# A change to a kernel

A Trainium2 kernel in raw Bass. Each change is traced through the code before it is run; then its result is given, and at the end why.

## The inputs

From the reference program:

~~~python
D_MODEL = 1024
BATCH = 1
SEQ = 1024
DEPTH = 1
DN_HEADS = 8
DN_HEAD_DIM = 64
DN_WIDTH = DN_HEADS * DN_HEAD_DIM
DN_CONV = 3
DN_CHUNK = 64
ATT_GROUPS = ((128, 1), (512, 4), (2048, 16))
N_GROUPS = 3
ATT_HEADS_PER_GROUP = 8
ATT_HEAD_DIM = 64
ATT_HEADS = N_GROUPS * ATT_HEADS_PER_GROUP
ATT_WIDTH = ATT_HEADS * ATT_HEAD_DIM
ATT_OUT_WIDTH = ATT_HEADS_PER_GROUP * ATT_HEAD_DIM
ATT_BLOCK = 64
ALIBI_MAX = 8.0
D_FF = 2816
FFN_CONV = 3
IN_PROJ_SIZES = (3 * DN_WIDTH, DN_WIDTH, 2 * DN_HEADS, 2 * DN_HEADS,
                 ATT_WIDTH, ATT_WIDTH, ATT_WIDTH, D_MODEL, D_MODEL)
D_IN_PROJ = 3 * DN_WIDTH + DN_WIDTH + 4 * DN_HEADS + 3 * ATT_WIDTH + 2 * D_MODEL
EPS = 1e-6
NEG_INF = -1e30
PLE_DIM = 256
NORM_EPS = 1e-6
S5_WIDTH = 512
S5_GROUP = 16
S5_GROUPS = S5_WIDTH // S5_GROUP
S5_STATE = 64
S5_DT_MIN = 1e-3
S5_DT_MAX = 1e-1
LRU_WIDTH = 1280
LRU_HEADS = 10
LRU_HEAD_DIM = LRU_WIDTH // LRU_HEADS
LRU_C = 8.0
CONV_WIDTH = 4
_drawn_inputs = setup_inputs
def setup_inputs(seed=0):
    out = dict(first_inputs(seed))
    for name, value in second_inputs(seed + 1).items():
        if name != "x":
            out[name + "_2"] = value
    return out
def setup_inputs(seed=0):
    import zlib
    import numpy as np
    out = dict(_drawn_inputs(seed))
    spreads = {}
    factors = {'attn_q_norm_w': 8.0,
     'attn_k_norm_w': 8.0,
     's5_a_re_2': 200.0,
     'lru_b_a_2': 50.268,
     'lru_b_x_2': 30.011,
     's5_a_im_2': 36.632,
     's5_log_dt_2': 39.192,
     's5_b_re_2': 49.44,
     's5_b_im_2': 50.256,
     's5_c_re_2': 50.496,
     's5_c_im_2': 49.784}
    for name, (base, spread) in spreads.items():
        noise = np.random.default_rng([zlib.crc32(name.encode()), seed]).standard_normal(out[name].shape)
        drawn = base * np.exp(spread * noise) if base else spread * noise
        out[name] = __import__('jax').numpy.asarray(drawn.astype(out[name].dtype))
    for name, factor in factors.items():
        out[name] = (out[name] * factor).astype(out[name].dtype)
    return out
~~~

## The kernel

This version passes the check below. Parts that the changes do not touch are left out, as marked.

~~~python
from contextlib import ExitStack
import numpy as np
import concourse.bass as bass
from concourse import mybir
F32 = mybir.dt.float32
F32R = mybir.dt.float32r
ALU = mybir.AluOpType
ACT = mybir.ActivationFunctionType
AXX = mybir.AxisListType.X
ds = bass.ds
P = 128
T = 1024
H = T // 2
# ... lines 14 to 19 left out
NT = 8
FT = 22
KB = 1024
DENSE = [
# ... lines 24 to 26 left out
    ("attnout", 4, [4, 4]),
# ... lines 28 to 68 left out
def last_block(name):
    n = 0
    for other, count, tiles in DENSE:
        n += count * len(tiles)
        if other == name:
            return n
# ... lines 75 to 126 left out
def program(nc, a, out):
    with ExitStack() as ctx:
# ... lines 129 to 131 left out
        def once(name):
            first.append(nc.alloc_semaphore(name))
            return first[-1]
        slab = ctx.enter_context(nc.sbuf_tensor("slab", [P, 207 * KB // 4], F32))
        base = nc.lookup_mloc(slab).addr
        def at(name, kb, shape, dt=F32):
            assert kb * KB + int(np.prod(shape[1:])) * 4 <= 207 * KB, name
            return nc.alloc_sbuf_tensor_at(name, shape, dt, offset=base + int(kb * KB))
# ... lines 140 to 155 left out
        IDENT, ONES, BLK = con("ident"), con("ones"), con("blk")
        DP = [ctx.enter_context(nc.psum_tensor(f"DP{i}", [P, T], F32)) for i in range(2)]
        B45 = ctx.enter_context(nc.psum_tensor("B45", [P, T], F32))
        B67 = ctx.enter_context(nc.psum_tensor("B67", [P, T], F32))
# ... lines 160 to 162 left out
        mm_done = sem("mm_done")
# ... lines 164 to 211 left out
        def product(pe, b, hi, lo, tiles=None, within=None):
            pe.wait_ge(w_split, b.n + 1)
            pe.wait_ge(psum_free[b.slot], b.loads - 1)
            for k in range(b.kt):
# ... lines 216 to 219 left out
                for w, x, one, end in ((WH, hi, k == 0, False), (WH, lo, False, False),
                                       (WL, hi, False, k == b.kt - 1)):
                    for half in range(2):
                        mm = pe.matmul(DP[b.slot][:, half * H:half * H + H], w[b.slot][:, k, :],
                                       x[:, k, half * H:half * H + H], start=one, stop=end)
            mm.then_inc(mm_done, 1)
        part_ready = sem("part_ready")
        part_read = sem("part_read")
        def product_into(pe, b, dst, k0, kt, hi, lo):
            for k in range(kt):
                for w, x, one, end in ((WH, hi, k == 0, False), (WH, lo, False, False),
                                       (WL, hi, False, k == kt - 1)):
                    for half in range(2):
                        mm = pe.matmul(dst[:, half * H:half * H + H], w[b.slot][:, k0 + k, :],
                                       x[:, k, half * H:half * H + H], start=one, stop=end)
            return mm
# ... lines 236 to 253 left out
        SQ = [at(f"SQ{i}", S0 + 4 * i, [P, T]) for i in range(2)]
# ... lines 255 to 273 left out
        def norm_pe(pe, c):
            for k in range(KD):
                pe.wait_ge(sq_ready, c.nt + k + 1)
                for half in range(2):
                    mm = pe.matmul(B67[:, half * H:half * H + H], ONES, SQ[k % 2][:, half * H:half * H + H],
                                   start=(k == 0), stop=(k == KD - 1))
                mm.then_inc(sq_used, 1)
# ... lines 281 to 300 left out
        VZ = at("VZ", S0 + 16, [P, 10, 2, P])
        SS = [at(f"SS{i}", S0 + 26 + 2 * i, [P, 2, 256]) for i in range(2)]
        PP = [at(f"PP{i}", S0 + 30 + 2 * i, [P, 2, 256]) for i in range(2)]
        PTS = [at(f"PTS{i}", S0 + 34 + 2 * i, [P, 4, P]) for i in range(2)]
# ... lines 305 to 310 left out
        BANK = [x[:, i * H:i * H + H] for x in (DP[0], DP[1], B45, B67) for i in range(2)]
        SPS, PTP, PVP, SUMS = BANK[4:6], BANK[6], BANK[7][:, 0:P], BANK[7][:, 256:256 + 4 * NT]
        bias_in = once("bias_in")
        rkb_ready, qa_ready, kraw_ready, vr_ready, asq_ready, sums_done, art_ready, rkt_ready, spread_ready, kz_done = (
            once(n) for n in ("rkb_ready", "qa_ready", "kraw_ready", "vr_ready", "asq_ready", "sums_done", "art_ready",
                              "rkt_ready", "spread_ready", "kz_done"))
        vt_ready, vn_ready, sb_ready = once("vt_ready"), once("vn_ready"), once("sb_ready")
        s_ready, s_read, mx_ready, nm_ready, p_ready, pt_ready, pt_evac, pv_ready, pv_evac = (once(n) for n in (
# ... lines 319 to 350 left out
        SEL = at("SEL", S0 + 44, [8, NPAIR, P])
# ... lines 352 to 354 left out
        sel_in = once("sel_in")
        st_t, st_evac, st_step, st_sub, st_exp, st_w = (once(n) for n in (
            "st_t", "st_evac", "st_step", "st_sub", "st_exp", "st_w"))
        wb_ready, wb_used, og_sum, gb_done = (once(n) for n in (
# ... lines 359 to 361 left out
        PAIRS = [B45, B67]
        def attn_pe(pe):
# ... lines 364 to 384 left out
            def values(i, t):
# ... lines 386 to 394 left out
                for h in range(2):
                    for c, (v, _) in enumerate(chunks):
                        n = h * len(chunks) + c
                        mm = pe.matmul(PVP, VZ[:, v, h, :], PTS[t % 2][:, n, :], start=(n == 0),
                                       stop=(n == 2 * len(chunks) - 1))
                mm.then_inc(pv_ready, 1)
# ... lines 401 to 405 left out
            def square_sums(i, pos):
# ... lines 407 to 410 left out
                for t in range(NT):
                    o = 16 * pos + 2 * t
                    sq = ASQ[:, P * t:P * t + P] if pos else att_tokens(i % NG, t)(ASQ[:, :])
                    mm = pe.matmul(SUMS[:, o:o + 2], sq, BLK[:, 0:P:64], start=True, stop=True)
                mm.then_inc(sums_done, 1)
# ... lines 416 to 458 left out
            def spread_w(n):
# ... lines 460 to 466 left out
                for half in range(2):
                    mm = pe.matmul(PAIRS[n % 2][:, half * H:half * H + H], SEL[:, p, :],
                                   STM[g][:, half * H:half * H + H], start=True, stop=True)
                mm.then_inc(wb_ready, 1)
# ... lines 471 to 484 left out
        def attn_act(act):
# ... lines 486 to 511 left out
            def spread_v(i):
# ... lines 513 to 516 left out
                for h in range(2):
                    o = slice(64 * h, 64 * h + 64)
# ... lines 519 to 534 left out
            def take_k(i):
# ... lines 536 to 539 left out
                for h in range(2):
                    r = slice(64 * h, 64 * h + 64)
# ... lines 542 to 611 left out
        def attn_dve(dve):
# ... lines 613 to 647 left out
            def scale_k(i):
                b = att_block(i, 1)
                dve.wait_ge(spread_ready, i + 1)
                for h in range(2):
                    r = slice(64 * h, 64 * h + 64)
# ... lines 653 to 722 left out
                        pool_sums(pool, p)
        def pool_sums(pool, p):
            for g in (1, 2):
                pool.wait_ge(wb_used, NG * p + g + 1)
                if g == 2:
                    pool.wait_ge(og_sum, 2 * p + 1)
                pool.tensor_tensor(OG[0][:, p, :], OG[0][:, p, :], OG[g][:, p, :], ALU.add).then_inc(og_sum, 1)
        SG = [at(f"SG{i}", S0 + 4 * i, [P, T]) for i in range(2)]
        sg_ready, sg_used, mx_done = sem("sg_ready"), sem("sg_used"), sem("mx_done")
        def mix_pe(pe, name):
            with pe.Fori(0, 8) as m:
                product(pe, Block(name, m, 0), XH, XL)
                product(pe, Block(name, m, 1), YH, YL)
        def mix_act(act, name, done):
            with act.Fori(0, 8) as m:
                b = Block(name, m, 0)
                act.wait_ge(mm_done, b.n + 1)
                act.wait_ge(sg_used, m + done)
                act.activation(SG[0][:, :], DP[b.slot][:, :], ACT.Sigmoid).then_inc(sg_ready, 1)
                act.wait_ge(sg_ready, m + (done + 1))
                act.sem_inc(psum_free[b.slot], 1)
        def mix_dve(dve, name, done, add, first):
            with dve.Fori(0, 8) as m:
                b = Block(name, m, 1)
                dve.wait_ge(mm_done, b.n + 1)
                dve.wait_ge(sg_ready, m + (done + 1))
                o = MX[:, ds(m, 1), :].rearrange("p a n -> p (a n)")
                if add:
                    dve.tensor_tensor(SG[1][:, :], SG[0][:, :], DP[b.slot][:, :], ALU.mult).then_inc(sg_used, 1)
                    dve.wait_ge(sg_used, m + (done + 1))
                    dve.tensor_tensor(o, o, SG[1][:, :], ALU.add).then_inc(mx_done, 1)
                else:
                    dve.tensor_tensor(o, SG[0][:, :], DP[b.slot][:, :], ALU.mult).then_inc(sg_used, 1)
                    dve.wait_ge(sg_used, m + (done + 1))
# ... lines 757 to 763 stand in the diff
        XX = [[at(f"XX{v}{e}", 120 + 4 * v + 2 * e, [P, 2, 2, P]) for e in range(2)] for v in range(2)]
        YY = [[at(f"YY{v}{e}", S0 + 38 + 4 * v + 2 * e, [P, 2, 2, P]) for e in range(2)] for v in range(2)]
        CM, SB = at("CM", S0, [P, 6, 2, 64]), at("SB", S0 + 3, [P, 2, P])
        CUM, ABN = at("CUM", S0 + 4, [P, 5, 2, NT, 8]), at("ABN", S0 + 6.5, [P, NT, 48])
        RB = [at(f"RB{e}", S0 + 8 + 2 * e, [P, 2, 2, P]) for e in range(2)]
        PM = [at(f"PM{e}", S0 + 12 + e, [P, 2, 2, 64]) for e in range(2)]
        TMP, V1, V2, OQ = (at(n, S0 + 14 + i, [P, 2, 2, 64]) for i, n in enumerate(("TMP", "V1", "V2", "OQ")))
        KN = at("KN", S0 + 18, [P, NT, P])
        VB = at("VB", S0 + 22, [P, 2, NT, P])
        OD, OSQ = at("OD", S0 + 30, [P, NT, P]), at("OSQ", S0 + 34, [P, NT, P])
        PSC = at("PSC", S0 + 46, [P, 3, 2, NT, 2])
        RK = [at(f"RK{i}", S0 + 46.375 + 0.125 * i, [P, 2, NT, 2]) for i in range(2)]
        EGT = at("EGT", S0 + 46.625, [P, 2 * NT, NPAIR])
        SS16 = at("SS16", S0 + 46.875, [P, 2 * NT])
        VT, CVT = at("VT", 116, [P, T]), at("CVT", 124, [P, T])
        DSQ = at("DSQ", S0 + 38, [P, T])
        mx_dram = nc.dram_tensor("mx_dram", [P, KD, T], F32, kind="Internal").ap()
        AB = at("AB", 96, [48, T])
        AB1, AB2 = at("AB1", 100, [16, T]), at("AB2", 104, [16, T])
        NEA = at("NEA", 108, [16, 1])
        PT_X, PT_U, PT_E = BANK[0:2], BANK[2:4], BANK[4:6]
        PT_V, PT_S = BANK[6], BANK[7]
        cm_in, mx_out = once("cm_in"), once("mx_out")
        mx_in = [once(f"mx_in{i}") for i in range(4)]
        ab_set, ab_act, ab_dve, abt, abn_ready, cum_ps, cum_act, cum_dve = (once(n) for n in (
# ... lines 789 to 796 stand in the diff
        lp_ready, lpm_ready, lxt_ready, lx_ready, lu_ready, ly_ready = ([once(f"{n}{e}") for e in range(2)] for n in (
            "lp_ready", "lpm_ready", "lxt_ready", "lx_ready", "lu_ready", "ly_ready"))
        ks_ready, qs_ready, tmp_ready, oq_ready, v_ps, v1_ready, v2_ready, ds_ready, qkv_ready, st_ready, oqs_ready, \
            o_done = (once(n) for n in ("ks_ready", "qs_ready", "tmp_ready", "oq_ready", "v_ps", "v1_ready", "v2_ready",
                                        "ds_ready", "qkv_ready", "st_ready", "oqs_ready", "o_done"))
        o_sq, o_red, o_w, o_root, o_scale, o_norm, o_turned, oa_done = (once(n) for n in (
            "o_sq", "o_red", "o_w", "o_root", "o_scale", "o_norm", "o_turned", "oa_done"))
        NL = 6
        NGRP = NPAIR * NT
        def grp(n):
            return n // NT, n % NT, n % 2, n // 2 % 2
        def chunk(s, d):
            return 7 - s if d else s
        def toks(s, d):
            return slice(P * chunk(s, d), P * chunk(s, d) + P)
        def updates(n):
            return n // NT * 7 + n % NT
        def twice(v):
            return v.rearrange("p (a k) -> p a k", a=1).broadcast_to([P, 2, P])
        def part(x, l, t):
            return x.rearrange("p (m t b) -> p t m b", t=2, b=2 << l)[:, t]
        def halves(y, l):
            b = 2 << l
# ... lines 820 to 825 stand in the diff
            sp.wait_ge(gb_done, m + 1)
            sp.dma_start(mx_dram[:, m, :], GB[m][:, :]).then_inc(mx_out, 16)
        def mx_fill(sp):
            sp.wait_ge(mx_out, 128)
            sp.wait_ge(qkv_ready, NGRP - 2)
            sp.dma_start(MX[:, 0:2, :], mx_dram[:, 0:2, :]).then_inc(mx_in[0], 16)
            for e in range(2):
                sp.wait_ge(lu_ready[e], 16 * NL)
            sp.dma_start(MX[:, 4:6, :], mx_dram[:, 4:6, :]).then_inc(mx_in[2], 16)
            sp.dma_start(MX[:, 6:8, :], mx_dram[:, 6:8, :]).then_inc(mx_in[3], 16)
            sp.wait_ge(qkv_ready, NGRP)
            sp.dma_start(MX[:, 2:4, :], mx_dram[:, 2:4, :]).then_inc(mx_in[1], 16)
        def out_block(m):
            return Block("attnout", m // 2, m % 2)
        def attnout_pe(pe):
            def ab_turn(k):
                if k == 2:
                    pe.wait_ge(ab_act, 5)
                    pe.wait_ge(ab_dve, 2)
                    for c in range(NT):
                        tr = pe.transpose(B45[:, 48 * c:48 * c + 48], AB[:, P * c:P * c + P], IDENT[0:48, 0:48])
                    tr.then_inc(abt, 1)
            def cum_sums(k):
                if k == 2:
                    pe.wait_ge(abn_ready, 1)
                    for kind in range(2):
                        for d in range(2):
                            o = H + (2 * kind + d) * 64
                            mm = pe.matmul(B45[:, o:o + 64].rearrange("p (c h) -> p c h", h=8),
                                           con("ones") if kind else con("tri", d, P), ABN[:, :, 8 * d:8 * d + 8],
                                           start=True, stop=True)
                    mm.then_inc(cum_ps, 1)
            for m in range(8):
                product(pe, out_block(m), YHB, YL, None if m else lambda k: ((yh_ready, k + 1), (yl_ready, k + 1)),
                        within={3: ab_turn, 5: cum_sums}.get(m))
# ... lines 861 to 871 left out
        def attnout_dve(dve):
            dve.wait_ge(og_sum, 2 * NPAIR)
            dve.memset(AB[:, :], 0.0).then_inc(ab_set, 1)
            for m in range(8):
# ... lines 876 to 886 left out
                if m == 5:
# ... lines 888 to 894 left out
                    for h in range(2):
                        r = slice(64 * h, 64 * h + 64)
                        dve.tensor_copy(EGT[r, :, :], CUM[r, 3].rearrange("p d c (q h) -> p h (d c) q", h=2)[:, h]
                                        ).then_inc(cum_dve, 1)
        def delta_pe(pe):
            def scan1(n):
# ... lines 901 to 903 left out
                else:
                    pe.wait_ge(st_zero, p + 1)
                    pe.wait_ge(vb_ready, p + 1)
                for d in range(2):
                    mm = pe.matmul(PT_S[:, P * d:P * d + P], KQ[:, 0, toks(s, d)], SB[:, d, :], start=True, stop=True)
                mm.then_inc(ks_ready, 1)
                if n:
                    pe.wait_ge(o_done, n)
                for d in range(2):
                    mm = pe.matmul(PT_V[:, P * d:P * d + P], KQ[:, 1, toks(s, d)], SB[:, d, :], start=True, stop=True)
                mm.then_inc(qs_ready, 1)
            def scan2(n):
                p, s, e, v = grp(n)
                pe.wait_ge(ly_ready[e], NL * (n // 2 + 1))
                pe.wait_ge(tmp_ready, n + 1)
                pe.wait_ge(oq_ready, n + 1)
                for d in range(2):
                    for h in range(2):
                        o = 256 + P * d + 64 * h
                        mm = pe.matmul(PT_V[:, o:o + 64], YY[v][e][:, d, h, :], TMP[:, d, h, :], start=True, stop=True)
                mm.then_inc(v_ps, 1)
            def scan3(n):
                p, s, e, v = grp(n)
                if s < 7:
                    pe.wait_ge(v2_ready, updates(n) + 1)
                    for d in range(2):
                        mm = pe.matmul(PT_S[:, 256 + P * d:256 + P * d + P], KN[:, chunk(s, d), :],
                                       V2[:, d].rearrange("p h n -> p (h n)"), start=True, stop=True)
                    mm.then_inc(ds_ready, 1)
                pe.wait_ge(v1_ready, n + 1)
                for d in range(2):
                    for h in range(2):
                        o = P * d + 64 * h
                        mm = pe.matmul(PT_V[:, o:o + 64], DQ[v][e][:, d, h, 1, :], V1[:, d, h, :], start=True, stop=True)
                mm.then_inc(qkv_ready, 1)
            def spread_g(n):
                p, s, e, v = grp(n)
                pe.wait_ge(rb_ready, n + 1)
                if n >= 2:
                    pe.wait_ge(y0_ready, n - 1)
                else:
                    pe.wait_ge(cum_dve, 4)
                for d in range(2):
                    mm = pe.matmul(PT_E[e][:, 256 * d:256 * d + 256], ONES, RB[e][:, d].rearrange("p h n -> p (h n)"),
                                   start=True, stop=True)
                mm.then_inc(r_ready, 1)
# ... lines 950 to 968 stand in the diff
                        tr = pe.transpose(PT_E[e][:, o:o + P], DQ[v][e][:, d, h, 0, :], IDENT)
                tr.then_inc(a_turned, 1)
            def turn_x0(n):
                p, s, e, v = grp(n)
                pe.wait_ge(x0_ready, n + 1)
                for d in range(2):
                    for h in range(2):
                        o = P * (2 * d + h)
                        tr = pe.transpose(PT_E[e][:, o:o + P], XX[v][e][:, d, h, :], IDENT)
                tr.then_inc(x_turned, 1)
            def times_a(n, l):
                p, s, e, v = grp(n)
                if l == 0:
                    pe.wait_ge(y0_ready, n + 1)
                if n // 2 * NL + l:
                    pe.wait_ge(ly_ready[e], n // 2 * NL + l)
                for d in range(2):
                    for h in range(2):
                        o = 64 * (2 * d + h)
                        mm = pe.matmul(PT_U[e][:, o:o + 64].rearrange("p (m b) -> p m b", b=2 << l),
                                       AA[v][e][:, d, h, :], part(YY[v][e][:, d, h, :], l, 1 - d), start=True, stop=True)
                mm.then_inc(lp_ready[e], 1)
            def turn_y(n, l):
                p, s, e, v = grp(n)
                if n // 2 * 5 + l > 1:
                    pe.wait_ge(lx_ready[e], n // 2 * 5 + l - 1)
                for d in range(2):
                    for h in range(2):
                        o = P * (2 * d + h)
                        tr = pe.transpose(PT_X[e][:, o:o + P], YY[v][e][:, d, h, :], IDENT)
                tr.then_inc(lxt_ready[e], 1)
            def times_x(n, l):
                p, s, e, v = grp(n)
                pe.wait_ge(lpm_ready[e], n // 2 * NL + l + 1)
                if l:
                    pe.wait_ge(lx_ready[e], n // 2 * 5 + l)
                for d in range(2):
                    for h in range(2):
                        o = 256 + 64 * (2 * d + h)
                        mm = pe.matmul(PT_U[e][:, o:o + 64], XX[v][e][:, d, h, :], PM[e][:, d, h, :],
                                       start=True, stop=True)
                mm.then_inc(lu_ready[e], 1)
# ... lines 1011 to 1017 left out
            def square_sums(p, i):
                pe.wait_ge(dsq_ready, 2 * p + i + 1)
                pe.wait_ge(kn_ready, p + 1)
                if i:
                    pe.wait_ge(rt_ready, 2 * p + 1)
                for c in range(NT):
                    o = 16 * i + 2 * c
                    mm = pe.matmul(PT_S[:, o:o + 2], DSQ[:, P * c:P * c + P], BLK[:, 0:P:64], start=True, stop=True)
                mm.then_inc(ss_ready, 1)
            def scans_first(p):
                a, b = NT * p - 2, NT * p - 1
                def hook(k):
                    if p and k == 1:
                        scan1(a)
                    if p < NPAIR and k == 2:
                        spread_g(NT * p)
                    if p and k == 3:
                        scan2(a)
                    if p < NPAIR and k == 4:
                        spread_g(NT * p + 1)
                    if p and k == 5:
                        scan3(a)
                    if p and k == 7:
                        scan1(b)
                return hook
            def scans_last(p):
                b = NT * p - 1
                def hook(k):
                    if p and k == 1:
                        scan2(b)
                    if p and k == 3:
                        scan3(b)
                    if k == 6:
                        pe.wait_ge(cv_silu, 3 * p + 1)
                        if p:
                            pe.wait_ge(o_done, NT * p)
                        for c in range(NT):
                            tr = pe.transpose(B67[:, P * c:P * c + P], KQ[:, 0, P * c:P * c + P], IDENT)
                        tr.then_inc(k_turned, 1)
                return hook
            def during_v(p):
                def hook(k):
                    if k == 1:
                        square_sums(p, 0)
                    if k == 5:
                        gram(NT * p, 0)
                        gram(NT * p + 1, 0)
                    if k == 7:
                        square_sums(p, 1)
                return hook
            def during_z(p):
                def hook(k):
                    if p and k == 0:
                        turn_o(p - 1)
                    if k == 2:
                        gram(NT * p, 1)
                        gram(NT * p + 1, 1)
                    if k == 4:
                        turn_a(NT * p)
                    if k == 5:
                        turn_a(NT * p + 1)
                    if k == 7:
                        pe.wait_ge(cv_silu, 3 * p + 3)
                        if p:
                            pe.wait_ge(oa_done, p)
                        else:
                            pe.wait_ge(rt_ready, 2)
                        for c in range(NT):
                            tr = pe.transpose(B67[:, P * c:P * c + P], VT[:, P * c:P * c + P], IDENT)
                        tr.then_inc(v_turned, 1)
                return hook
            def between(p, m, q):
                if m:
                    a = NT * p + 2 * m - 2
                    if q == 0:
                        scan1(a)
                    if q == 1:
                        scan2(a)
                    if q == 2:
                        scan3(a)
                    if q == 3:
                        scan1(a + 1)
                    if q == 4:
                        scan2(a + 1)
                    if q == 5:
                        scan3(a + 1)
                if m < 3:
                    n = NT * p + 2 * m + 2
                    if q == 0:
# ... lines 1107 to 1123 stand in the diff
                    if q == 11:
                        turn_x0(n + 1)
            for p in range(NPAIR):
                if p:
                    for e in range(2):
                        pe.wait_ge(lx_ready[e], 5 * 4 * p)
                product(pe, Block("dn", p, 0), XH, XL, within=scans_first(p))
                if p:
                    for e in range(2):
                        pe.wait_ge(ly_ready[e], NL * 4 * p)
                product(pe, Block("dn", p, 1), XH, XL, within=scans_last(p))
                product(pe, Block("dn", p, 2), XH, XL, within=during_v(p))
                product(pe, Block("dn", p, 3), XH, XL, within=during_z(p))
                turn_x0(NT * p)
                turn_x0(NT * p + 1)
                freed(pe, Block("dn", p, 2))
                freed(pe, Block("dn", p, 3))
                pe.wait_ge(cm_in, 16)
                for m in range(4):
                    a = NT * p + 2 * m
                    for l in range(NL):
                        times_a(a, l)
                        times_a(a + 1, l)
                        if l:
                            turn_y(a, l)
                            turn_y(a + 1, l)
                        between(p, m, 2 * l)
                        times_x(a, l)
                        times_x(a + 1, l)
                        between(p, m, 2 * l + 1)
            for e in range(2):
                pe.wait_ge(lx_ready[e], 5 * 16)
                pe.wait_ge(ly_ready[e], NL * 16)
            product(pe, Block("mixa", 0, 0), XH, XL, within=scans_first(NPAIR))
            scan2(NGRP - 1)
# ... lines 1159 to 1178 left out
        def delta_act(act):
# ... lines 1180 to 1200 left out
            def exponential(n):
                e = n % 2
                act.wait_ge(ex_ready, n + 1)
                act.activation(RB[e][:, :, :, :], RB[e][:, :, :, :], ACT.Exp).then_inc(e_ready, 1)
            def take_a(n):
                p, s, e, v = grp(n)
                act.wait_ge(a_turned, n + 1)
                for d in range(2):
                    for h in range(2):
                        o = P * (2 * d + h)
                        cp = act.activation(AA[v][e][:, d, h, :], PT_E[e][:, o:o + P], ACT.Copy,
                                            scale=PSC[:, 0, d, chunk(s, d), h:h + 1])
                cp.then_inc(aa_ready, 1)
            def take_y0(n):
                p, s, e, v = grp(n)
                act.wait_ge(x_turned, n + 1)
                act.activation(YY[v][e][:, :, :, :].rearrange("p d h n -> p (d h n)"), PT_E[e], ACT.Copy).then_inc(
# ... lines 1218 to 1223 left out
            def conv_mid(p, pos):
                b, i = Block("dn", p, pos), (1, 0, 2)[pos]
                act.wait_ge(mm_done, b.n + 1)
                if 3 * p + pos:
                    act.wait_ge(cv_silu, 3 * p + pos)
# ... lines 1229 to 1231 left out
                act.activation(CVT[:, :], DP[b.slot][:, :], ACT.Copy, scale=COL[:, o:o + 1]).then_inc(cv_mid, 1)
            def conv_silu(p, pos):
                act.wait_ge(cv_dve, 6 * p + 2 * pos + 2)
                dst = (KQ[:, 0, :], KQ[:, 1, :], VT[:, :])[pos]
                act.activation(dst, CVT[:, :], ACT.Silu).then_inc(cv_silu, 1)
                if pos < 2:
                    act.wait_ge(cv_silu, 3 * p + pos + 1)
                    if 2 * p + pos:
                        act.wait_ge(ss_ready, 2 * p + pos)
                    act.activation(DSQ[:, :], dst, ACT.Square).then_inc(dsq_ready, 1)
            def root(p, i):
                act.wait_ge(ss_ready, 2 * p + i + 1)
                act.activation(RK[p % 2][:, i].rearrange("p c h -> p (c h)"), PT_S[:, 16 * i:16 * i + 16], ACT.Sqrt,
                               bias=EPS).then_inc(rt_ready, 1)
            def o_square(p):
                act.wait_ge(o_done, NT * p + NT)
                act.activation(OSQ[:, :, :], OD[:, :, :], ACT.Square).then_inc(o_sq, 1)
            def o_roots(p):
                act.wait_ge(o_w, 2 * p + 2)
                act.activation(SS16[:, :], SS16[:, :], ACT.Sqrt, bias=EPS).then_inc(o_root, 1)
            def between(p, m, q):
                if m:
                    a = NT * p + 2 * m - 2
                    if q == 0:
                        scale_qs(a)
                    if q == 1:
                        values(a)
                    if q == 3:
                        scale_qs(a + 1)
                    if q == 4:
                        values(a + 1)
                if m < 3:
                    n = NT * p + 2 * m + 2
                    if q == 2:
# ... lines 1266 to 1274 stand in the diff
                    if q == 11:
                        take_y0(n + 1)
            for p in range(NPAIR):
                a, b = NT * p - 2, NT * p - 1
                if p:
                    scale_qs(a)
                exponential(NT * p)
                if p:
                    values(a)
                exponential(NT * p + 1)
                if p:
                    scale_qs(b)
                conv_mid(p, 0)
                if p:
                    values(b)
                conv_silu(p, 0)
                if p:
                    o_square(p - 1)
                act.wait_ge(k_turned, p + 1)
                act.activation(KN[:, :, :].rearrange("p c n -> p (c n)"), B67[:, :], ACT.Copy).then_inc(kn_ready, 1)
                conv_mid(p, 1)
                root(p, 0)
                if p:
                    o_roots(p - 1)
                conv_silu(p, 1)
                conv_mid(p, 2)
                root(p, 1)
                conv_silu(p, 2)
                take_a(NT * p)
                take_a(NT * p + 1)
                z = Block("dn", p, 3)
                act.wait_ge(mm_done, z.n + 1)
                act.activation(OA[:, p, :], DP[z.slot][:, :], ACT.Silu).then_inc(z_ready, 1)
                act.wait_ge(z_ready, p + 1)
                act.sem_inc(psum_free[z.slot], 1)
                take_y0(NT * p)
                take_y0(NT * p + 1)
                for m in range(4):
                    a = NT * p + 2 * m
                    for l in range(NL):
                        if l:
                            take_x(a, l)
                            take_x(a + 1, l)
                        between(p, m, 2 * l)
                        between(p, m, 2 * l + 1)
            for n in (NGRP - 2, NGRP - 1):
                scale_qs(n)
                values(n)
            o_square(NPAIR - 1)
            o_roots(NPAIR - 1)
        def delta_dve(dve):
            def exponents(n):
                p, s, e, v = grp(n)
                dve.wait_ge(r_ready, n + 1)
                for d in range(2):
                    for h in range(2):
                        o, i = 256 * d + P * h, 2 * p + h
                        x = dve.scalar_tensor_tensor(out=RB[e][:, d, h, :], in0=PT_E[e][:, o:o + P],
                                                     scalar=CUM[:, 0, d, chunk(s, d), i:i + 1], in1=con("mneg", d, P),
                                                     op0=ALU.subtract, op1=ALU.add)
# ... lines 1335 to 1344 stand in the diff
                x.then_inc(dec_ready, 1)
            def residual(n):
                p, s, e, v = grp(n)
                dve.wait_ge(ks_ready, n + 1)
                for d in range(2):
                    for h in range(2):
                        o, c = P * d + 64 * h, chunk(s, d)
                        x = dve.scalar_tensor_tensor(out=TMP[:, d, h, :], in0=PT_S[:, o:o + 64],
                                                     scalar=PSC[:, 1, d, c, h:h + 1],
                                                     in1=VB[:, d, c, 64 * h:64 * h + 64], op0=ALU.mult, op1=ALU.add)
                x.then_inc(tmp_ready, 1)
            def update(n):
                p, s, e, v = grp(n)
                dve.wait_ge(ds_ready, updates(n) + 1)
                for d in range(2):
                    for h in range(2):
                        r, o = slice(64 * h, 64 * h + 64), 256 + P * d + 64 * h
                        x = SB[r, d, 64 * h:64 * h + 64]
                        c = NT * d + chunk(s, d)
                        x = dve.scalar_tensor_tensor(out=x, in0=x, scalar=EGT[r, c, p:p + 1], in1=PT_S[r, o:o + 64],
                                                     op0=ALU.mult, op1=ALU.add)
                x.then_inc(st_ready, 1)
            def outputs(n):
                p, s, e, v = grp(n)
                dve.wait_ge(qkv_ready, n + 1)
                if s < 4:
                    dve.wait_ge(oq_ready, n + 1)
                else:
                    dve.wait_ge(oqs_ready, 4 * p + s - 3)
                for d in range(2):
                    x = dve.tensor_tensor(OD[:, chunk(s, d), :], PT_V[:, P * d:P * d + P],
                                          OQ[:, d].rearrange("p h n -> p (h n)"), ALU.add)
                x.then_inc(o_done, 1)
            def masked(n, l):
                p, s, e, v = grp(n)
# ... lines 1380 to 1420 left out
                                  ALU.mult).then_inc(o_norm, 1)
            def o_out(p):
                dve.wait_ge(o_turned, p + 1)
                dve.wait_ge(z_ready, p + 1)
                dve.scalar_tensor_tensor(out=OA[:, p, :], in0=B67[:, :], scalar=col("dnw"), in1=OA[:, p, :],
                                         op0=ALU.mult, op1=ALU.mult).then_inc(oa_done, 1)
            def inverse_root(p, i):
                dve.wait_ge(rt_ready, 2 * p + i + 1)
                r = RK[p % 2][:, i].rearrange("p c h -> p (c h)")
                dve.reciprocal(r, r).then_inc(rk_ready, 1)
                dve.wait_ge(rk_ready, 2 * p + i + 1)
            def between(p, m, q):
                if m:
                    a = NT * p + 2 * m - 2
                    if q == 0:
                        residual(a)
                    if q == 2:
                        update(a)
                        outputs(a)
                    if q == 3:
                        residual(a + 1)
                    if q == 5:
                        update(a + 1)
                        outputs(a + 1)
                if m < 3:
                    n = NT * p + 2 * m + 2
                    if q == 1:
                        exponents(n)
                    if q == 3:
                        exponents(n + 1)
                    if q == 4:
                        decayed(n, 0)
                    if q == 5:
                        decayed(n + 1, 0)
                    if q == 6:
# ... lines 1456 to 1464 stand in the diff
                    residual(a)
                exponents(NT * p)
                if p:
                    update(a)
                    outputs(a)
                exponents(NT * p + 1)
                if p:
                    residual(b)
                taps(p, 0)
                if p:
# ... lines 1475 to 1485 stand in the diff
                inverse_root(p, 0)
                rk = RK[p % 2][:, 0].rearrange("p (d c) h -> p d c h", d=1).broadcast_to([P, 2, NT, 2])
                dve.tensor_tensor(PSC[:, 0], beta(p), rk, ALU.mult)
                for i in (1, 2):
                    dve.tensor_tensor(PSC[:, i], CUM[:, i, :, :, 2 * p:2 * p + 2], rk, ALU.mult)
                if p:
                    o_scaled(p - 1)
                decayed(NT * p, 0)
                decayed(NT * p + 1, 0)
                if p:
                    o_out(p - 1)
                taps(p, 2)
                inverse_root(p, 1)
                decayed(NT * p, 1)
                decayed(NT * p + 1, 1)
                dve.wait_ge(v_turned, p + 1)
                for d in range(2):
                    x = dve.tensor_tensor(VB[:, d].rearrange("p c (h n) -> p c h n", h=2),
                                          B67[:, :].rearrange("p (c h n) -> p c h n", c=NT, h=2),
                                          beta(p)[:, d].rearrange("p c (h k) -> p c h k", k=1).broadcast_to(
                                              [P, NT, 2, 64]), ALU.mult)
                x.then_inc(vb_ready, 1)
                dve.wait_ge(vb_ready, p + 1)
                dve.wait_ge(st_zero, p + 1)
                for m in range(4):
                    a = NT * p + 2 * m
                    for l in range(NL):
                        masked(a, l)
                        masked(a + 1, l)
                        between(p, m, 2 * l)
                        corrected(a, l)
                        corrected(a + 1, l)
                        between(p, m, 2 * l + 1)
            a, b = NGRP - 2, NGRP - 1
            residual(a)
# ... lines 1521 to 1527 left out
        def delta_pool(pool):
            def spread(n):
                p, s, e, v = grp(n)
                if n >= 2:
                    pool.wait_ge(dec_ready, 2 * n - 2)
# ... lines 1533 to 1560 left out
            pool.wait_ge(mm_done, last_block("attnout"))
# ... lines 1562 to 1713 left out
        BZ = at("BZ", 8, [P, 2, NP5, 16])
# ... lines 1715 to 1730 left out
        s5p_in, pr_chain, pr_dt, pr_angle, pr_act, pr_xb, pr_ca, pr_kl, pr_ep = (once(n) for n in (
            "s5p_in", "pr_chain", "pr_dt", "pr_angle", "pr_act", "pr_xb", "pr_ca", "pr_kl", "pr_ep"))
        pr_w1t, pr_w1, pr_kps, pr_ks, pr_zero, pr_out = (once(n) for n in (
            "pr_w1t", "pr_w1", "pr_kps", "pr_ks", "pr_zero", "pr_out"))
        HALF = [x[:, i * H:i * H + H] for x in BANKS for i in range(2)]
# ... lines 1736 to 1771 left out
        def prep_pe(pe):
# ... lines 1773 to 1782 left out
            for n in range(8):
                g = n % 2
                r = slice(64 * g, 64 * g + 64)
                for i in range(4):
                    t = 4 * (n // 2) + i
                    for ri in range(2):
                        mm = pe.matmul(HALF[n][0:16, P * i:P * i + P], BZ[r, ri, t, :],
                                       KL[r, ri, t].rearrange("p j c -> p (j c)"), start=(ri == 0), stop=(ri == 1))
                mm.then_inc(pr_kps, 1)
# ... lines 1792 to 1896 left out
        with nc.Block() as block:
            @block.sync
            def _(sp):
# ... lines 1900 to 1934 left out
                sp.wait_ge(mm_done, last_block("mixa"))
# ... lines 1936 to 1970 left out
            def _(act):
# ... lines 1972 to 1981 left out
                mx_split(act, None, 0, MX, last_block("mixa"))
# ... lines 1983 to 2030 left out
        SV = [at(f"SV{i}", S0 + 32.5 + 4 * i, [P, 2, 4, P]) for i in range(2)]
# ... lines 2032 to 2035 left out
        WS = [at(f"WS{i}", 70 + 4 * i, [P, 2, 4, P]) for i in range(2)]
# ... lines 2037 to 2077 left out
        def s5_pe(pe):
# ... lines 2079 to 2098 left out
            for b in range(4):
                pe.wait_ge(ws_in[b % 2], 16 * (b // 2 + 1))
                for ri in range(2):
                    for i in range(4):
                        for g in range(2):
                            mm = pe.matmul(HALF[2 * b + ri][64 * g:64 * g + 64, P * i:P * i + P],
                                           WS[b % 2][:, ri, i, 64 * g:64 * g + 64], U5[:, 2 * (4 * b + i) + g, :],
                                           start=True, stop=True)
                mm.then_inc(p_ps, 1)
# ... lines 2108 to 2113 left out
            for b in range(4):
# ... lines 2115 to 2117 left out
                for g in range(2):
                    r = slice(64 * g, 64 * g + 64)
                    for i in range(4):
# ... lines 2121 to 2123 left out
                        mm = pe.matmul(o, SV[b % 2][r, 1, i, :], WS[b % 2][r, 1, i, :], start=False, stop=True)
                mm.then_inc(y_ps, 1)
# ... lines 2126 to 2135 left out
        def s5_act(act):
# ... lines 2137 to 2182 left out
            act.wait_ge(mm_done, last_block("glu"))
# ... lines 2184 to 2258 left out
        def s5_pool(pool):
# ... lines 2260 to 2272 left out
            for p in range(NPAIR):
                pool.wait_ge(yh_ready, 8 + p + 1)
                pool.wait_ge(mm_done, last_block("glu"))
# ... lines 2276 to 2348 left out
        def lru_act(act):
# ... lines 2350 to 2358 left out
            act.wait_ge(mm_done, last_block("mixs"))
# ... lines 2360 to 2480 left out
        def lru_pool(pool):
            pool.wait_ge(mm_done, last_block("mixs"))
# ... lines 2483 to 2532 left out
        def end_act(act):
            act.wait_ge(mm_done, last_block("lru"))
# ... lines 2535 to 2544 left out
            mx_split(act, None, KD, MX, last_block("gatel"))
# ... lines 2546 to 2771 left out
~~~

## The check

Each version is built for the chip and then run in the instruction-level simulator with its race detector on. The run must end, and the outputs must be finite and agree with the reference within bounds. A version can fail by a data race, a semaphore race, a deadlock, NaN or inf, wrong values, a read of memory that it has not written, or a refusal by the build. The simulator fills memory that was never written with NaN and refuses most reads of bytes that still belong to an earlier tile. The race detector takes semaphore waits and drains, with what follows from them, as order. Queue order serves between TensorE's matmuls and transposes, except in the row-tile case below; on another engine it does not order a compute instruction's write after an earlier compute instruction's read, whatever the distance. It also counts as data races, when nothing orders them, two engines on one PSUM bank and 32-partition quadrant, reads included; two matmuls from different row tiles of one tiling mode into one bank and quadrant; and two Pool instructions in which different Q7 cores both read or both write the same 16 partitions, the cores being counted from each operand's start partition. A wait on an engine's compute instruction covers its earlier compute instructions. Most reads of SBUF or PSUM bytes last written under another tensor's name are refused, padding included.

## Change 1, to the kernel above

~~~diff
--- before.py
+++ after.py
@@ -757,7 +757,7 @@
                     dve.sem_inc(mx_done, 1)
                 dve.wait_ge(mx_done, m + (done + 1))
                 dve.sem_inc(psum_free[b.slot], 1)
-        KQ, KZ = at("KQ", 64, [P, 2, T]), at("KZ", 72, [P, 2, T])
+        KQ = at("KQ", 64, [P, 2, T])
         OA = at("OA", 80, [P, NPAIR, T])
         DQ = [[at(f"DQ{v}{e}", 96 + 8 * v + 4 * e, [P, 2, 2, 2, P]) for e in range(2)] for v in range(2)]
         AA = [[at(f"AA{v}{e}", 112 + 4 * v + 2 * e, [P, 2, 2, P]) for e in range(2)] for v in range(2)]
@@ -789,8 +789,8 @@
             "ab_set", "ab_act", "ab_dve", "abt", "abn_ready", "cum_ps", "cum_act", "cum_dve"))
         cv_mid, cv_dve, cv_silu, dsq_ready, ss_ready, rt_ready, rk_ready, z_ready = (once(n) for n in (
             "cv_mid", "cv_dve", "cv_silu", "dsq_ready", "ss_ready", "rt_ready", "rk_ready", "z_ready"))
-        kz_ready, k_turned, kn_ready, v_turned, vb_ready, st_zero = (once(n) for n in (
-            "kz_ready", "k_turned", "kn_ready", "v_turned", "vb_ready", "st_zero"))
+        k_turned, kn_ready, v_turned, vb_ready, st_zero = (once(n) for n in (
+            "k_turned", "kn_ready", "v_turned", "vb_ready", "st_zero"))
         rb_ready, r_ready, ex_ready, e_ready, g_ready, dec_ready, a_turned, aa_ready, x0_part, x0_ready, x_turned, \
             y0_ready = (once(n) for n in ("rb_ready", "r_ready", "ex_ready", "e_ready", "g_ready", "dec_ready",
                                           "a_turned", "aa_ready", "x0_part", "x0_ready", "x_turned", "y0_ready"))
@@ -820,6 +820,8 @@
             whole = y[:, :, :, :]
             row = whole.ap[0]
             return bass.AP(whole.tensor, whole.offset + b, ap=[[row[0], row[1]], [2 * P - b, 2], [2 * b, P // b], [1, b]])
+        def turn_of(n, d):
+            return n // 2 * 4 + 2 * d + n % 2 + 1
         def beta(p):
             return ABN[:, :, 32:48].rearrange("p c (d h) -> p d c h", d=2)[:, :, :, 2 * p:2 * p + 2]
         def mx_spill(sp, m):
@@ -950,19 +952,19 @@
             def gram(n, d):
                 p, s, e, v = grp(n)
                 if d == 0:
-                    pe.wait_ge(ex_ready, n + 1)
+                    pe.wait_ge(ex_ready, n // 2 * 2 + 2)
                     if s < 2:
-                        pe.wait_ge(kz_ready, p + 1)
                         pe.wait_ge(cv_silu, 3 * p + 2)
                 else:
-                    pe.wait_ge(dec_ready, 2 * n + 1)
+                    pe.wait_ge(dec_ready, turn_of(n, 0))
                 for h in range(2):
-                    mm = pe.matmul(PT_E[e][:, 256 * h:256 * h + 256].rearrange("p (a n) -> p a n", a=2),
-                                   KZ[:, h, toks(s, d)], KQ[:, :, toks(s, d)], start=True, stop=True)
+                    mm = pe.matmul(PT_E[h][:, 256 * e:256 * e + 256].rearrange("p (a n) -> p a n", a=2),
+                                   KQ[64 * h:64 * h + 64, 0, toks(s, d)], KQ[64 * h:64 * h + 64, :, toks(s, d)],
+                                   start=True, stop=True)
                 mm.then_inc(g_ready, 1)
             def turn_a(n):
                 p, s, e, v = grp(n)
-                pe.wait_ge(dec_ready, 2 * n + 2)
+                pe.wait_ge(dec_ready, turn_of(n // 2 * 2 + 1, 1))
                 for d in range(2):
                     for h in range(2):
                         o = P * (2 * d + h)
@@ -1107,17 +1109,14 @@
                         spread_g(n)
                     if q == 1:
                         spread_g(n + 1)
-                    if q == 3:
+                    if q == 4:
                         gram(n, 0)
-                    if q == 4:
                         gram(n + 1, 0)
-                    if q == 5:
+                    if q == 6:
                         gram(n, 1)
-                    if q == 6:
                         gram(n + 1, 1)
-                    if q == 7:
+                    if q == 8:
                         turn_a(n)
-                    if q == 8:
                         turn_a(n + 1)
                     if q == 10:
                         turn_x0(n)
@@ -1266,9 +1265,8 @@
                         exponential(n)
                     if q == 4:
                         exponential(n + 1)
-                    if q == 7:
+                    if q == 8:
                         take_a(n)
-                    if q == 8:
                         take_a(n + 1)
                     if q == 10:
                         take_y0(n)
@@ -1335,10 +1333,10 @@
                 x.then_inc(ex_ready, 1)
             def decayed(n, d):
                 p, s, e, v = grp(n)
-                dve.wait_ge(g_ready, 2 * n + d + 1)
+                dve.wait_ge(g_ready, turn_of(n, d))
                 dve.wait_ge(e_ready, n + 1)
                 for h in range(2):
-                    x = dve.scalar_tensor_tensor(out=DQ[v][e][:, d, h], in0=PT_E[e][:, 256 * h:256 * h + 256].rearrange(
+                    x = dve.scalar_tensor_tensor(out=DQ[v][e][:, d, h], in0=PT_E[h][:, 256 * e:256 * e + 256].rearrange(
                                                      "p (a n) -> p a n", a=2),
                                                  scalar=RK[p % 2][:, 0, chunk(s, d), h:h + 1],
                                                  in1=twice(RB[e][:, d, h, :]), op0=ALU.mult, op1=ALU.mult)
@@ -1456,9 +1454,6 @@
                         decayed(n, 1)
                     if q == 7:
                         decayed(n + 1, 1)
-            dve.wait_ge(mm_done, last_block("attnout"))
-            for h in range(2):
-                dve.memset(KZ[64 - 64 * h:128 - 64 * h, h, :], 0.0)
             for p in range(NPAIR):
                 a, b = NT * p - 2, NT * p - 1
                 if p:
@@ -1475,11 +1470,6 @@
                     outputs(b)
                     dve.wait_ge(qs_ready, NT * p)
                 dve.memset(SB[:, :, :], 0.0).then_inc(st_zero, 1)
-                dve.wait_ge(cv_silu, 3 * p + 1)
-                for h in range(2):
-                    r = slice(64 * h, 64 * h + 64)
-                    x = dve.tensor_copy(KZ[r, h, :], KQ[r, 0, :])
-                x.then_inc(kz_ready, 1)
                 if p:
                     o_sums(p - 1)
                 taps(p, 1)
~~~

### Trace

1. The diff, hunk by hunk.
   - `KZ` (72 KB) is dropped; `KQ` stays at 64.
   - The semaphore `kz_ready` is dropped.
   - `turn_of(n, d)` is added: `n // 2 * 4 + 2 * d + n % 2 + 1`.
   - `gram` changes its waits (`ex_ready`, `dec_ready`), contracts over 64 partitions of `KQ`, and writes `PT_E[h]` at columns 256e instead of `PT_E[e]` at 256h. `turn_a` waits for `turn_of(n // 2 * 2 + 1, 1)`.
   - PE `between` puts the grams at q = 4 and 6 and both `turn_a` at q = 8.
   - ACT `between` moves `take_a(n)` from q = 7 to 8.
   - `decayed` waits for `g_ready >= turn_of(n, d)` and reads `PT_E[h]` at 256e.
   - DVE loses the `last_block("attnout")` wait and the `KZ` memsets.
   - DVE loses the `cv_silu` wait, the `KZ` copies and the `kz_ready` increment.

2. `KZ` and `kz_ready`. Every printed use goes: the memsets, the copies, the matmul operand and the wait. Whether a left-out line names them cannot be told. The zero padding in `KZ` made a 128-row contraction pick one head; a contraction over `64 * h:64 * h + 64` gives the same sum without it. Output is [128, 2, 128], 256 columns, as before.

3. New operand legality. Both operands start at partition 0 (h = 0) or 64 (h = 1), which are legal row starts. The output starts at partition 0. Columns 256e to 256e+255 lie inside one 512-column bank. `KQ` is written by `conv_silu`; `gram(n, 0)` for s < 2 keeps `cv_silu >= 3p + 2`, so both K and Q exist. Later s follow on the same PE queue. This closes.

4. Row tiles. Could two row tiles of one mode hit one bank? Rows 0-63 write only `PT_E[0]` and rows 64-127 only `PT_E[1]`, for both values of e. `spread_g`, `turn_a` and `turn_x0` use all 128 rows, another mode. Each matmul of a gram is start=True, stop=True, so clearing bits loses no partial sum. This closes.

5. The removed DVE waits. The first DVE work in the loop is now `exponents(0)`, which waits `r_ready >= 1`. That comes from `spread_g(0)` inside the dn product, behind all attnout matmuls on PE, and the Trainium skill (TensorE page) has matmuls complete in program order. The `SB` memset follows it. The removed `cv_silu` wait served the `KZ` copy; the body of `taps` is left out.

6. Counts. PE issues (n,0), (n+1,0), (n,1), (n+1,1) for even n. For n = 0, `g_ready` becomes 1, 2, 3, 4; `turn_of` gives (0,0)=1, (1,0)=2, (0,1)=3, (1,1)=4. For n = 14: 29, 30, 31, 32. For n = 30: 61, 62, 63, 64. DVE runs `decayed` in that order too, so `dec_ready` counts match.

7. Deadlock. `gram(n, 0)` at q = 4 needs `ex_ready >= n + 2`, from DVE `exponents(n + 1)` at q = 3, which needs `spread_g(n + 1)` at q = 1. `gram(n, 1)` at q = 6 needs `decayed(n, 0)` at q = 4. `turn_a` at q = 8 needs `decayed(n + 1, 1)` at q = 7, which needs grams from q = 6. `take_a` at q = 8 follows. No cycle appears, in the prologue either.

8. Entry into the banks. `gram(n, 0)` now writes both banks. Are both `exponents` reads over? `ex_ready >= n // 2 * 2 + 2` demands both of the pair, for example 4 for n = 2. Older `take_y0` reads were covered by `spread_g(n)` and `spread_g(n + 1)`. Closed by that wait.

9. Between grams of a pair. `BANK[4:6]` are the two halves of `B45`, so `PT_E[0]` and `PT_E[1]` are one bank each. Take n = 2. `gram(2, 0)` writes columns 0-255 of both banks and raises `g_ready` to 5. Immediately after it PE issues `gram(3, 0)`, columns 256-511 of both banks, needing only `ex_ready >= 4`, already met. DVE `decayed(2, 0)` waits `g_ready >= turn_of(2, 0)` = 5 and `e_ready >= 3`, then reads columns 0-255 of both banks. Does anything put `gram(3, 0)` before that read? Its increment is the sixth, and DVE asks for five. The e_ready chain goes through `exponential`, which waits `ex_ready`, not a gram. On DVE the preceding `masked(a + 1, 2)` has its waits left out; the `lp_ready` increment it would consume, from `times_a(a + 1, 2)`, comes before the grams on PE. Does anything put the read before `gram(3, 0)`? That gram with d = 0 waits on no `dec_ready`. Neither direction is ordered.

10. What the pair touches. All 128 partitions of one bank are written by PE and read by DVE. The columns are disjoint, but the Trainium skill (PSUM page) says different addresses in one bank and quadrant still collide, and the check counts it. Before the change `gram(3, 0)` wrote `PT_E[1]` while `decayed(2, 0)` read `PT_E[0]`, which kept the two engines on separate banks.

11. The reverse side. `gram(2, 1)` at q = 6 waits `dec_ready >= turn_of(2, 0)` = 5, only `decayed(2, 0)`. `decayed(3, 0)` is the sixth and reads columns 256-511 of both banks on DVE at q = 5. PE reaches q = 6 after `times_a(a + 1, 3)`, whose `ly_ready` wait points to `corrected` with l = 2, ahead of `decayed(3, 0)` on DVE. This pair is unordered as well. Likewise `gram(3, 1)` waits 6 while `decayed(2, 1)`, released at `g_ready` 7, reads the same banks.

12. First meeting. In the prologue, `during_v(0)` at k = 5 issues `gram(0, 0)` then `gram(1, 0)`. `decayed(0, 0)` needs `g_ready >= 1`; `inverse_root(0, 0)` before it needs `rt_ready`, fed by `square_sums(0, 0)` at k = 1, ahead of the grams. The same gap exists there, and repeats for all 16 pairs.

13. Weighing. Arithmetic, operands and counts look consistent and no cycle shows, so deadlock and wrong values rank low. The bank layout now puts both chunks of a pair in both banks, while the waits separate only one chunk's access. In the steady loop DVE is released just as PE starts the next gram into the same bank. The forecast is a PSUM bank race between `gram` and `decayed`.

Verdict before the run: it fails with a data race (chance of passing: 7 in 100).

### Result

The version failed with a data race.

~~~text
PsumBankConflict: PSUM bank conflict (core 0): DVE READ(B45) and the earlier PE WRITE(B45) both use PSUM bank 4, partitions 0-31, and nothing orders them: the earlier instruction is PE instruction #3817 and engine DVE is only synchronized with PE instructions through #3816.
Prior Instruction I-12242 :  PE Matmult wait:S[cv_silu]>=2 out=[dt.float32@B45_set+256:[[1024, 128], [1, 256]]] in=[dt.float32@KQ_114_set+128:[[2048, 64], [1024, 2], [1, 128]], dt.float32@KQ_114_set+128:[[2048, 64], [1, 128]]] start_tensor_calc=True stop_tensor_calc=True tile_size=(64, 128) tile_position=(0, 0) 
Current Instruction I-5511 : DVE TensorScalarPtr wait:S[e_ready]>=1 out=[dt.float32@DQ00_116_set:[[1024, 128], [1, 256]]] in=[dt.float32@B45_set:[[1024, 128], [1, 256]], dt.float32@RK0_149_set:[[32, 128], [1, 1]], dt.float32@RB0_136_set:[[512, 128], [0, 2], [1, 128]]] op0=AluOpType.mult reverse0=False op1=AluOpType.mult reverse1=False apply_transpose=False is_tensor_scalar_addr=False is_scalar_tensor_tensor=True is_tensor_tensor_scan=False negate_second_output=False 
~~~

## Trying a fix

Step 9, repeated in the prologue by step 12, found this: `gram(1, 0)` is PE #3817 (columns 256 on, bank 4) and `decayed(0, 0)` reads after #3816. Both directions need pair-wide waits; step 11 gives the reverse side. Separate banks per row tile must stay.

~~~diff
--- before.py
+++ after.py
@@ -957,5 +957,5 @@
                         pe.wait_ge(cv_silu, 3 * p + 2)
                 else:
-                    pe.wait_ge(dec_ready, turn_of(n, 0))
+                    pe.wait_ge(dec_ready, turn_of(n // 2 * 2 + 1, 0))
                 for h in range(2):
                     mm = pe.matmul(PT_E[h][:, 256 * e:256 * e + 256].rearrange("p (a n) -> p a n", a=2),
@@ -1334,5 +1334,5 @@
             def decayed(n, d):
                 p, s, e, v = grp(n)
-                dve.wait_ge(g_ready, turn_of(n, d))
+                dve.wait_ge(g_ready, turn_of(n // 2 * 2 + 1, d))
                 dve.wait_ge(e_ready, n + 1)
                 for h in range(2):
~~~

`decayed` now starts after both grams of its direction, and the direction 1 grams start after both direction 0 reads. For the first pair the counts are 2, 2, 4. PE reaches both grams at q = 4 and 6 without needing a later `decayed`, so no cycle appears; the prologue also closes. The main risk is a hidden fault in left-out lines that leaned on the removed `KZ` waits, such as `taps` or the Pool `spread`; that looks smaller than the fault mended. Chance of passing: 86 in 100.

The patched version passed the check.

The run confirms the patched version under the check; it was not run on a chip. The two wait lines cure the fault in both directions; neither was tested alone. They give up overlap: for even n, `decayed(n, 0)` can no longer run beside `gram(n + 1, 0)`, which separate banks had allowed. The layout and 64-row contraction stay. The forecast's risk over `taps` and the Pool `spread` rested on left-out lines; no such fault showed.

## Why change 1 failed

The deciding rule is that two engines may not access one PSUM bank and 32-partition quadrant unordered, whatever the columns; it stands in the check and on the PSUM page of the Trainium skill. Before the change, `PT_E[e]` gave each chunk of a pair its own bank. The same page measures such collisions on trn2 as status 1004 with mostly wrong reads, so a chip is exposed when the accesses overlap.

The trace in hindsight. Steps 9 and 12 decided it and hold; step 12 names the very pair reported. Step 11's further pairs were not reported. The patched version closes them too: `gram(2, 1)` now waits for `dec_ready` 6, and `decayed(2, 1)` for `g_ready` 8, raised by `gram(3, 1)`. Steps 5, 9 and 11 leaned on bodies left out (`taps`, `masked`, `corrected`). Step 12 does too, since `taps(0, 0)` and `taps(0, 1)` run on DVE before `decayed(0, 0)`, but the message confirms its finding.

To carry over. When matmul outputs are regrouped so that two work items share a PSUM bank in disjoint columns, check every matmul into that bank against every read of it by another engine in the same 32-partition quadrant. Either the read waits for the matmul, or the matmul waits for the read.
